# A change to a kernel

A Trainium2 kernel in Tile. Each change is traced through the code before it is run; then its result is given, and at the end why.

## The inputs

From the reference program:

~~~python
D_MODEL = 2048
BATCH = 1
SEQ = 256
DEPTH = 1
MEM_LEN = 256
EPS = 1e-6
SG_CHUNK = 128
SG_GROUPS = 8
SG_WIDTH = D_MODEL // 2
SG_GROUP_DIM = SG_WIDTH // SG_GROUPS
GLA_HEADS = 4
GLA_DK = D_MODEL // 2
GLA_DV = D_MODEL
GLA_HEAD_K = GLA_DK // GLA_HEADS
GLA_HEAD_V = GLA_DV // GLA_HEADS
GLA_GATE_RANK = 16
GLA_TAU = 16.0
GLA_CHUNK = 64
GLA_LOG_DECAY_MIN = -1.0
XA_HEADS = 4
XA_HEAD_DIM = 128
XA_WIDTH = XA_HEADS * XA_HEAD_DIM
D_FF = 5632
CONV_WIDTH = 3
IN_SPLITS = (2 * SG_WIDTH, GLA_DK, GLA_DK, GLA_DV, GLA_DV, GLA_GATE_RANK, D_MODEL, D_MODEL)
N_IN = 2 * SG_WIDTH + 2 * GLA_DK + 2 * GLA_DV + GLA_GATE_RANK + 2 * D_MODEL
kernel_name = 'hybrid_sgmlp_gla_xattn_convffn_block'
_drawn_inputs = setup_inputs
def setup_inputs(seed: int = 0) -> dict:
    key = jax.random.key(seed)
    ks = jax.random.split(key, 32)
    f32 = jnp.float32
    def nrm(k, shape, scale):
        return jax.random.normal(k, shape, f32) * scale
    def gain(k, shape):
        return 1.0 + 0.1 * jax.random.normal(k, shape, f32)
    L, D = DEPTH, D_MODEL
    return {
        'x': nrm(ks[0], (BATCH, SEQ, D), 1.0),
        'mem': nrm(ks[1], (BATCH, MEM_LEN, D), 1.0),
        'pre_norm_mix': gain(ks[2], (L, D)),
        'w_in': nrm(ks[3], (L, D, N_IN), D ** -0.5),
        'sg_ln_g': gain(ks[4], (L, SG_WIDTH)),
        'sg_ln_b': nrm(ks[5], (L, SG_WIDTH), 0.02),
        'sg_w': nrm(ks[6], (L, SG_GROUPS, SG_CHUNK, SG_CHUNK), SG_CHUNK ** -0.5),
        'sg_b': gain(ks[7], (L, SG_GROUPS, SG_CHUNK)),
        'gla_w_gate2': nrm(ks[8], (L, GLA_GATE_RANK, GLA_DK), GLA_GATE_RANK ** -0.5),
        'gla_b_gate': nrm(ks[9], (L, GLA_DK), 0.1),
        'gla_norm_g': gain(ks[10], (L, GLA_HEAD_V)),
        'w_proj_a': nrm(ks[11], (L, SG_WIDTH, D), SG_WIDTH ** -0.5),
        'w_proj_b': nrm(ks[12], (L, GLA_DV, D), GLA_DV ** -0.5),
        'w_out': nrm(ks[13], (L, D, D), D ** -0.5),
        'post_norm_mix': gain(ks[14], (L, D)),
        'pre_norm_xa': gain(ks[15], (L, D)),
        'mem_norm_g': gain(ks[16], (L, D)),
        'xa_wq': nrm(ks[17], (L, D, XA_WIDTH), D ** -0.5),
        'xa_wk': nrm(ks[18], (L, D, XA_WIDTH), D ** -0.5),
        'xa_wv': nrm(ks[19], (L, D, XA_WIDTH), D ** -0.5),
        'xa_wo': nrm(ks[20], (L, XA_WIDTH, D), XA_WIDTH ** -0.5),
        'post_norm_xa': gain(ks[21], (L, D)),
        'pre_norm_ffn': gain(ks[22], (L, D)),
        'ffn_w_up': nrm(ks[23], (L, D, 2 * D_FF), D ** -0.5),
        'ffn_conv_w': nrm(ks[24], (L, CONV_WIDTH, 2 * D_FF), CONV_WIDTH ** -0.5),
        'ffn_conv_b': nrm(ks[25], (L, 2 * D_FF), 0.02),
        'ffn_w_down': nrm(ks[26], (L, D_FF, D), D_FF ** -0.5),
        'post_norm_ffn': gain(ks[27], (L, D)),
    }
def setup_inputs(seed=0):
    import zlib
    import numpy as np
    out = dict(_drawn_inputs(seed))
    spreads = {}
    factors = {'sg_ln_b': 7.495, 'gla_b_gate': 2.765, 'ffn_conv_b': 4.082}
    for name, (base, spread) in spreads.items():
        noise = np.random.default_rng([zlib.crc32(name.encode()), seed]).standard_normal(out[name].shape)
        drawn = base * np.exp(spread * noise) if base else spread * noise
        out[name] = __import__('jax').numpy.asarray(drawn.astype(out[name].dtype))
    for name, factor in factors.items():
        out[name] = (out[name] * factor).astype(out[name].dtype)
    return out
~~~

## The kernel

This version passes the check below. Parts that the changes do not touch are left out, as marked.

~~~python
import math
from contextlib import ExitStack
import numpy as np
import concourse.bass as bass
import concourse.tile as tile
from concourse import mybir
from concourse._compat import with_exitstack
F32 = mybir.dt.float32
F32R = mybir.dt.float32r
AF = mybir.ActivationFunctionType
ALU = mybir.AluOpType
AX = mybir.AxisListType
P = 128
S = 256
NT = S // P
D = 2048
KD = D // P
SGW = 1024
SGG = 8
H = 4
DK = 1024
DV = 2048
HV = DV // H
XW = 512
FF = 5632
# ... lines 26 to 32 stand in the diff
C_SGB = C_CW + 3 * NJ
N_COLS = C_SGB + SGG
K_ID, K_M0, K_M1 = 0, P, 3 * P
N_CONST = 5 * P
@with_exitstack
def block_kernel(ctx: ExitStack, tc: tile.TileContext, a, out):
    nc = tc.nc
    def pool(stack, name, bufs=1, space=None, side=None):
        kw = {"space": space} if space is not None else {}
        if side is not None:
            kw["side"] = side
        return stack.enter_context(tc.tile_pool(name=name, bufs=bufs, **kw))
    const = pool(ctx, "const")
    wpool = pool(ctx, "wpool")
    psum = pool(ctx, "psum", 1, bass.MemoryType.PSUM)
    stat = pool(ctx, "stat", 4)
# ... lines 49 to 106 stand in the diff
            nc.vector.tensor_tensor(out=dst_lo, in0=src, in1=dst_hi.bitcast(F32), op=ALU.subtract)
        else:
# ... lines 109 to 131 stand in the diff
                           scale=cols[:, c0 + k:c0 + k + 1])
    def transp_split(src, t, dst, k0, name):
        tp = aux_psum(name)
        for i in range(4):
            nc.tensor.transpose(tp[:, i * P:(i + 1) * P], src[:, i * P:(i + 1) * P], ident)
        tv = tp.rearrange("p (k c) -> p k c", k=4)
        split_psum(dst[:, k0:k0 + 4, 0, t * P:(t + 1) * P], dst[:, k0:k0 + 4, 1, t * P:(t + 1) * P], tv)
    def load_tok(src, p, tag, name, bufs=2):
        ts = []
        for t in range(NT):
            x = p.tile([P, D], F32, tag=tag, bufs=bufs, name=f"{name}_{t}")
            nc.sync.dma_start(out=x, in_=src[t * P:(t + 1) * P, :])
            ts.append(x)
        return ts
    def bcast(p, src, n, tag, name):
# ... lines 147 to 234 stand in the diff
                        e = EK[:, f, :, :] if which == "k" else E1[:, f, 0:4:2, :]
                        nc.vector.tensor_tensor(
                            out=T[:, fi, 0:S].rearrange("p (a c) -> p a c", a=2),
                            in0=tq.rearrange("p (a c) -> p a c", a=2), in1=e, op=ALU.mult)
                        if which == "k":
                            nc.vector.tensor_tensor(out=T[:, fi, S:S + P], in0=tq[:, 0:P], in1=E1[:, f, 1, :], op=ALU.mult)
                        else:
                            nc.vector.tensor_tensor(out=T[:, fi, S:S + P], in0=tq[:, P:S], in1=E1[:, f, 3, :], op=ALU.mult)
                aps = aux_psum(f"att_{h}")
                for i, c in enumerate((0, P, S)):
# ... lines 245 to 326 stand in the diff
            sp = pool(st, "mg", side="right")
            for n in range(4):
                acc = [None] * NT
                for wm, wp, yT, K in ((a["w_ma"], a["w_pa"], yaT, SGW // P), (a["w_mb"], a["w_pb"], ybT, KD)):
                    ps = tok_block(wm, n, hT, KD, "m")
# ... lines 332 to 338 stand in the diff
                        pr = sp.tile([P, 512], F32, tag="pr", bufs=5, name=f"pr_{n}_{t}")
                        nc.vector.tensor_tensor(out=pr, in0=ps[t], in1=sgs[t], op=ALU.mult)
                        if acc[t] is None:
                            acc[t] = pr
                        else:
                            nc.vector.tensor_tensor(out=pr, in0=pr, in1=acc[t], op=ALU.add)
                            transp_split(pr, t, mT, 4 * n, f"mt_{n}_{t}")
    res = pool(ctx, "res", side="left")
    x3 = [res.tile([P, D], F32, name=f"x3_{t}") for t in range(NT)]
    with ExitStack() as xa:
        yp = pool(xa, "yp1", side="left")
        x2 = [yp.tile([P, D], F32, name=f"x2_{t}") for t in range(NT)]
        memT = yp.tile([P, KD, NT, S], F32R, name="memT")
# ... lines 352 to 361 stand in the diff
        kT = xp.tile([P, H, S], F32, name="kT")
        qT = xp.tile([P, H, S], F32, name="qT")
        vt = xp.tile([P, NT, XW], F32, name="vt")
        def head_feat(w, j, xT, dst, name):
            ps = feat_block(w, j, xT, name)
            tq = xp.tile([P, S], F32, tag="tq", bufs=2, name="tqx")
            nc.scalar.copy(out=tq, in_=ps[:, S:2 * S])
# ... lines 369 to 380 stand in the diff
                    h = 2 * h2 + i
                    nc.tensor.matmul(sps[:, i * S:(i + 1) * S], qT[:, h, t * P:(t + 1) * P], kT[:, h, :],
                                     start=True, stop=True)
# ... lines 384 to 394 stand in the diff
                for i in range(2):
                    nc.vector.tensor_scalar_mul(pn[:, i, :], pn[:, i, :], ri[:, i:i + 1])
                pns.append(pn)
        vps = tok_block(a["xa_wv"], 0, memT, KD, "xv")
        for t in range(NT):
            nc.scalar.copy(out=vt[:, t, :], in_=vps[t])
        oT = xp.tile([P, H, NT, S], F32R, name="oT")
        for h in range(H):
            tp = aux_psum(f"ptp_{h}")
            for m in range(NT):
                for t in range(NT):
                    nc.tensor.transpose(tp[:, (m * NT + t) * P:(m * NT + t + 1) * P],
                                        pns[t * 2 + h // 2][:, h % 2, m * P:(m + 1) * P], ident)
            pT = xp.tile([P, NT, S], F32, tag="pT", bufs=2, name=f"pT_{h}")
            nc.vector.tensor_copy(out=pT, in_=tp.rearrange("p (m s) -> p m s", m=2))
            ops = aux_psum(f"xo_{h}")
            for m in range(NT):
# ... lines 412 to 455 stand in the diff
    return np.ascontiguousarray(
        w.reshape(K // (ku * P), ku, P, N // 512, 512).transpose(3, 0, 2, 1, 4)
    ).reshape(N // 512, K // (ku * P), P, UW)
def _feat_layout(w):
    K, N = w.shape
    ku = UW // P
    return np.ascontiguousarray(
        w.reshape(K // (ku * P), ku, P, N // P, P).transpose(3, 0, 2, 1, 4)
    ).reshape(N // P, K // (ku * P), P, UW)
def _constants():
    i = np.arange(P)
    s, t = i[:, None], i[None, :]
    mid = (((t >= 64) & (s >= 64) & (s <= t)).astype(np.float32)
           - ((t < 64) & (s > t) & (s < 64)).astype(np.float32))
    after = (s > t).astype(np.float32)
    upto = (s <= t).astype(np.float32)
    return np.concatenate([np.eye(P, dtype=np.float32), mid, after, mid, upto], axis=1)
def kernel(**inputs):
# ... lines 474 to 477 left out
    o = np.cumsum([0, 2 * SGW, DK, DK, DV, DV, 16, D, D])
    part = {n: w_in[:, o[i]:o[i + 1]] for i, n in enumerate(("sg", "q", "k", "v", "og", "glr", "ma", "mb"))}
    gate2 = np.zeros((33, DK), np.float32)
    gate2[:16] = w["gla_w_gate2"][0]
    gate2[32] = w["gla_b_gate"][0]
    glr = np.zeros((D, P), np.float32)
    glr[:, :16] = part["glr"]
    def col(v):
        return v.reshape(-1, P).T
    cols = np.concatenate(
# ... lines 488 to 491 left out
        axis=1,
    )
    arrays = {
        "x": w["x"].reshape(S, D),
        "mem": w["mem"].reshape(S, D),
        "cols": cols,
        "kst": _constants(),
        "gate2": gate2,
        "sg_wT": w["sg_w"][0].transpose(2, 0, 1),
        "sg_ln_g": w["sg_ln_g"][0],
        "sg_ln_b": w["sg_ln_b"][0],
        "gla_norm_g": w["gla_norm_g"][0],
# ... lines 504 to 506 left out
        "w_glr": _feat_layout(glr),
        "w_q": _feat_layout(part["q"]),
        "w_k": _feat_layout(part["k"]),
        "xa_wq": _feat_layout(w["xa_wq"][0]),
        "xa_wk": _feat_layout(w["xa_wk"][0]),
        "w_up": _feat_layout(w["ffn_w_up"][0]),
        "w_v": _tok_layout(part["v"]),
        "w_og": _tok_layout(part["og"]),
        "w_sg": _tok_layout(part["sg"]),
        "w_ma": _tok_layout(part["ma"]),
        "w_mb": _tok_layout(part["mb"]),
        "w_pa": _tok_layout(w["w_proj_a"][0]),
        "w_pb": _tok_layout(w["w_proj_b"][0]),
        "w_o": _tok_layout(w["w_out"][0]),
        "xa_wv": _tok_layout(w["xa_wv"][0]),
        "xa_wo": _tok_layout(w["xa_wo"][0]),
        "w_dn": _tok_layout(w["ffn_w_down"][0]),
# ... lines 524 to 530 left out
    out = nc.dram_tensor("out_0", (S, D), F32, kind="ExternalOutput").ap()
# ... lines 532 to 535 left out
~~~

## The check

Each version is built for the chip and then run in the instruction-level simulator with its race detector on. The run must end, and the outputs must be finite and agree with the reference within bounds. A version can fail by a data race, a semaphore race, a deadlock, NaN or inf, wrong values, a read of memory that it has not written, or a refusal by the build. The simulator fills memory that was never written with NaN and refuses most reads of bytes that still belong to an earlier tile. Tile gives a tile its slot at its first write; tiles of one tag take their slots in the order in which the code first writes them, while other ready work may be reordered; a deadlock over slots is found when the kernel is built.

## Change 1, to the kernel above

~~~diff
--- before.py
+++ after.py
@@ -26,7 +26,8 @@
 KF = FF // P
 NJ = 2 * KF
 EPS = 1e-6
-UW = 1024
+UW = 2048
+HW = 1024
 C_MIX, C_XA, C_MEM, C_FFN = 0, KD, 2 * KD, 3 * KD
 C_CB = 4 * KD
 C_CW = C_CB + NJ
@@ -49,58 +50,95 @@
     cols = const.tile([P, N_COLS], F32, name="cols")
     kst = const.tile([P, N_CONST], F32, name="kst")
     neg_half = const.tile([P, 2], F32, name="neg_half")
+    ones = const.tile([P, P], F32, name="ones")
     nc.gpsimd.memset(neg_half, -0.5)
+    nc.gpsimd.memset(ones, 1.0)
     ident = kst[:, K_ID:K_ID + P]
     def mm_psum(name):
         return psum.tile([P, 512], F32, tag="mm", bufs=6, name=name)
     def aux_psum(name):
         return psum.tile([P, 512], F32, tag="aux", bufs=2, name=name)
-    def split_unit(src):
-        raw = wpool.tile([P, UW], F32, tag="raw", bufs=6, name="raw")
-        nc.sync.dma_start(out=raw, in_=src)
-        hi = wpool.tile([P, UW], F32R, tag="hi", bufs=3, name="hi")
-        lo = wpool.tile([P, UW], F32R, tag="lo", bufs=3, name="lo")
+    def split_half(raw):
+        hi = wpool.tile([P, HW], F32R, tag="hi", bufs=4, name="hi")
+        lo = wpool.tile([P, HW], F32R, tag="lo", bufs=4, name="lo")
         nc.scalar.copy(out=hi, in_=raw)
         nc.vector.tensor_tensor(out=lo, in0=raw, in1=hi.bitcast(F32), op=ALU.subtract)
         return hi, lo
-    def tok_block(w, n, xT, K, name):
+    def load_raw(src):
+        raw = wpool.tile([P, UW], F32, tag="raw", bufs=3, name="raw")
+        nc.sync.dma_start(out=raw, in_=src)
+        return [raw[:, i * HW:(i + 1) * HW] for i in range(UW // HW)]
+    def pieces(w, n, nu):
+        for u in range(nu):
+            for half in load_raw(w[n, u]):
+                yield split_half(half)
+    def tok_mm(ps, xT, k, t, wh, wl, first, last):
+        xh = xT[:, k, 0, t * P:(t + 1) * P]
+        xl = xT[:, k, 1, t * P:(t + 1) * P]
+        nc.tensor.matmul(ps, xh, wh, start=first, stop=False)
+        nc.tensor.matmul(ps, xl, wh, start=False, stop=False)
+        nc.tensor.matmul(ps, xh, wl, start=False, stop=last)
+    def tok_block(w, n, xT, K, name, srcs=None):
         ps = [mm_psum(f"{name}_{n}_{t}") for t in range(NT)]
-        ku = UW // 512
-        for u in range(K // ku):
-            hi, lo = split_unit(w[n, u])
-            for kk in range(ku):
-                k = u * ku + kk
-                wh = hi[:, kk * 512:(kk + 1) * 512]
-                wl = lo[:, kk * 512:(kk + 1) * 512]
-                for t in range(NT):
-                    xh = xT[:, k, 0, t * P:(t + 1) * P]
-                    xl = xT[:, k, 1, t * P:(t + 1) * P]
-                    nc.tensor.matmul(ps[t], xh, wh, start=k == 0, stop=False)
-                    nc.tensor.matmul(ps[t], xl, wh, start=False, stop=False)
-                    nc.tensor.matmul(ps[t], xh, wl, start=False, stop=k == K - 1)
+        kp = HW // 512
+        for i, (hi, lo) in enumerate(srcs if srcs is not None else pieces(w, n, K * 512 // UW)):
+            for kk in range(kp):
+                k = i * kp + kk
+                c = slice(kk * 512, (kk + 1) * 512)
+                for t in range(NT):
+                    tok_mm(ps[t], xT, k, t, hi[:, c], lo[:, c], k == 0, k == K - 1)
         return ps
+    def feat_piece(ps, xT, i, hi, lo):
+        kp = HW // P
+        for kk in range(kp):
+            k = i * kp + kk
+            c = slice(kk * P, (kk + 1) * P)
+            big = (ps, hi[:, c], xT[:, k, :, :])
+            small = (ps[:, S:2 * S], lo[:, c], xT[:, k, 0, :])
+            if k < KD - 1:
+                nc.tensor.matmul(*big, start=k == 0, stop=False)
+                nc.tensor.matmul(*small, start=False, stop=False)
+            else:
+                nc.tensor.matmul(*small, start=False, stop=False)
+                nc.tensor.matmul(*big, start=False, stop=True)
     def feat_block(w, j, xT, name):
         ps = mm_psum(f"{name}_{j}")
-        ku = UW // P
-        for u in range(KD // ku):
-            hi, lo = split_unit(w[j, u])
-            for kk in range(ku):
-                k = u * ku + kk
-                big = (ps, hi[:, kk * P:(kk + 1) * P], xT[:, k, :, :])
-                small = (ps[:, S:2 * S], lo[:, kk * P:(kk + 1) * P], xT[:, k, 0, :])
-                if k < KD - 1:
-                    nc.tensor.matmul(*big, start=k == 0, stop=False)
-                    nc.tensor.matmul(*small, start=False, stop=False)
-                else:
-                    nc.tensor.matmul(*small, start=False, stop=False)
-                    nc.tensor.matmul(*big, start=False, stop=True)
+        for i, (hi, lo) in enumerate(pieces(w, j, KD * P // UW)):
+            feat_piece(ps, xT, i, hi, lo)
         return ps
-    def rstd_of(ss, eps_scale, name):
+    def feat_pair(w, js, xT, name):
+        pss = [mm_psum(f"{name}_{j}") for j in js]
+        raws = [load_raw(w[j, 0]) for j in js]
+        for i in range(UW // HW):
+            for ps, raw in zip(pss, raws):
+                feat_piece(ps, xT, i, *split_half(raw[i]))
+        return pss
+    def rstd_of(ss, scale, name, out_=None):
         ms = stat.tile([P, 1], F32, tag="ms", name=f"ms_{name}")
-        nc.vector.tensor_scalar(out=ms, in0=ss, scalar1=eps_scale, scalar2=EPS, op0=ALU.mult, op1=ALU.add)
-        r = stat.tile([P, 1], F32, tag="rs", name=f"rs_{name}")
+        nc.vector.tensor_scalar(out=ms, in0=ss, scalar1=scale, scalar2=EPS, op0=ALU.mult, op1=ALU.add)
+        r = stat.tile([P, 1], F32, tag="rs", name=f"rs_{name}") if out_ is None else out_
         nc.gpsimd.tensor_tensor(out=r, in0=ms, in1=neg_half[:, 0:1], op=ALU.pow)
         return r
+    def row_rstd(xs, p, name):
+        rs = []
+        for t in range(NT):
+            ss4 = stat.tile([P, 4], F32, tag="ss4", name=f"ss4_{name}_{t}")
+            for n in range(4):
+                junk = p.tile([P, 512], F32, tag="junk", bufs=2, name=f"jk_{name}")
+                nc.scalar.activation(out=junk, in_=xs[t][:, n * 512:(n + 1) * 512], func=AF.Square,
+                                     accum_out=ss4[:, n:n + 1])
+            ss = stat.tile([P, 1], F32, tag="ss", name=f"ss_{name}_{t}")
+            nc.vector.reduce_sum(out=ss, in_=ss4, axis=AX.X)
+            r = const.tile([P, 1], F32, name=f"r_{name}_{t}")
+            rs.append(rstd_of(ss, 1.0 / D, f"{name}_{t}", r))
+        return rs
+    def row_bcast(rs, dst, name):
+        tp = aux_psum(f"rb_{name}")
+        for t in range(NT):
+            dg = stat.tile([P, P], F32, tag="dg", bufs=2, name=f"dg_{name}_{t}")
+            nc.vector.tensor_scalar_mul(dg, ident, rs[t])
+            nc.tensor.matmul(tp[:, t * P:(t + 1) * P], ones, dg, start=True, stop=True)
+        nc.scalar.copy(out=dst, in_=tp[:, 0:S])
     def split_psum(dst_hi, dst_lo, src, scale=None):
         if scale is None:
             nc.scalar.copy(out=dst_hi, in_=src)
@@ -109,23 +147,14 @@
             nc.scalar.activation(out=dst_hi, in_=src, func=AF.Copy, scale=scale)
             nc.vector.scalar_tensor_tensor(
                 out=dst_lo, in0=src, scalar=scale, in1=dst_hi.bitcast(F32), op0=ALU.mult, op1=ALU.subtract)
-    def norm_T(xs, c0, dst, name):
-        dgs = []
-        for t in range(NT):
-            ss = stat.tile([P, 1], F32, tag="ss", name=f"ss_{name}_{t}")
-            junk = dst[:, t * 4:(t + 1) * 4].rearrange("p a b c -> p (a b c)")
-            nc.scalar.activation(out=junk, in_=xs[t], func=AF.Square, accum_out=ss)
-            r = rstd_of(ss, 1.0 / D, f"{name}_{t}")
-            dg = stat.tile([P, P], F32, tag="dg", name=f"dg_{name}_{t}")
-            nc.vector.tensor_scalar_mul(dg, ident, r)
-            dgs.append(dg)
+    def gain_T(xs, c0, dst, name):
         for k2 in range(KD // 2):
-            tp = aux_psum(f"ntp_{name}_{k2}")
+            tp = mm_psum(f"ntp_{name}_{k2}")
             for kk in range(2):
                 for t in range(NT):
                     k = 2 * k2 + kk
-                    nc.tensor.matmul(tp[:, (kk * NT + t) * P:(kk * NT + t + 1) * P],
-                                     xs[t][:, k * P:(k + 1) * P], dgs[t], start=True, stop=True)
+                    nc.tensor.transpose(tp[:, (kk * NT + t) * P:(kk * NT + t + 1) * P],
+                                        xs[t][:, k * P:(k + 1) * P], ident)
             for kk in range(2):
                 k = 2 * k2 + kk
                 split_psum(dst[:, k, 0, :], dst[:, k, 1, :], tp[:, kk * S:(kk + 1) * S],
@@ -147,88 +176,202 @@
         b = p.tile([P, n], F32, tag=tag, name=name)
         nc.sync.dma_start(out=b, in_=src.partition_broadcast(P))
         return b
-    def post_norm(w, xT, K, xs, gbc, ygs, p, name):
+    def post_norm(w, xT, K, xs, gbc, ygs, p, name, groups, done=None):
         ss4 = [stat.tile([P, 4], F32, tag="ss4", name=f"ss4_{name}_{t}") for t in range(NT)]
-        for n in range(4):
-            ps = tok_block(w, n, xT, K, name)
-            for t in range(NT):
-                sl = slice(n * 512, (n + 1) * 512)
-                junk = p.tile([P, 512], F32, tag="junk", bufs=2, name=f"jk_{name}")
-                nc.scalar.activation(out=junk, in_=ps[t], func=AF.Square, accum_out=ss4[t][:, n:n + 1])
-                nc.vector.tensor_tensor(out=ygs[t][:, sl], in0=ps[t], in1=gbc[:, sl], op=ALU.mult)
-        outs = []
-        for t in range(NT):
+        def leave(ps, n, t):
+            sl = slice(n * 512, (n + 1) * 512)
+            junk = p.tile([P, 512], F32, tag="junk", bufs=2, name=f"jk_{name}")
+            nc.scalar.activation(out=junk, in_=ps, func=AF.Square, accum_out=ss4[t][:, n:n + 1])
+            nc.vector.tensor_tensor(out=ygs[t][:, sl], in0=ps, in1=gbc[:, sl], op=ALU.mult)
+        def finish(t):
             ss = stat.tile([P, 1], F32, tag="ss", name=f"ssy_{name}_{t}")
             nc.vector.reduce_sum(out=ss, in_=ss4[t], axis=AX.X)
             r = rstd_of(ss, 1.0 / D, f"y{name}_{t}")
-            nc.vector.scalar_tensor_tensor(
-                out=ygs[t], in0=ygs[t], scalar=r, in1=xs[t], op0=ALU.mult, op1=ALU.add)
-            outs.append(ygs[t])
-        return outs
+            for n in range(4):
+                sl = slice(n * 512, (n + 1) * 512)
+                nc.vector.scalar_tensor_tensor(
+                    out=ygs[t][:, sl], in0=ygs[t][:, sl], scalar=r, in1=xs[t][:, sl], op0=ALU.mult, op1=ALU.add)
+                if done is not None:
+                    done(t, sl)
+        for ns in groups:
+            last = 3 in ns
+            if len(ns) == 1:
+                ps = tok_block(w, ns[0], xT, K, name)
+                for t in range(NT):
+                    leave(ps[t], ns[0], t)
+                if last:
+                    for t in range(NT):
+                        finish(t)
+            else:
+                held = [list(pieces(w, n, K * 512 // UW)) for n in ns]
+                for t in range(NT):
+                    for n, hl in zip(ns, held):
+                        ps = mm_psum(f"{name}_{n}_{t}")
+                        for k in range(K):
+                            hi, lo = hl[k // 2]
+                            c = slice(k % 2 * 512, (k % 2 + 1) * 512)
+                            tok_mm(ps, xT, k, t, hi[:, c], lo[:, c], k == 0, k == K - 1)
+                        leave(ps, n, t)
+                    if last:
+                        finish(t)
     mt = ctx.enter_context(ExitStack())
     with ExitStack() as mix:
         mp = pool(mix, "mp", side="left")
         hT = mp.tile([P, KD, NT, S], F32R, name="hT")
+        yaT = mp.tile([P, SGW // P, NT, S], F32R, name="yaT")
+        gl = mix.enter_context(ExitStack())
+        ep = pool(gl, "gexp", side="right")
+        E1 = ep.tile([P, 8, 4, P], F32, name="E1")
+        EK = ep.tile([P, 8, 2, P], F32, name="EK")
+        rbc = ep.tile([P, S], F32, name="rbc")
+        glr = ep.tile([33, S], F32, name="glr")
+        gate2 = ep.tile([33, DK], F32, name="gate2")
+        kr = ep.tile([P, 4, P], F32R, name="kr")
         with ExitStack() as st:
-            sp = pool(st, "sp0", side="right")
-            xs = load_tok(a["x"], sp, "x0", "x0")
-            nc.sync.dma_start(out=cols, in_=a["cols"])
-            nc.sync.dma_start(out=kst, in_=a["kst"])
-            norm_T(xs, C_MIX, hT, "mix")
-        ybT = mp.tile([P, KD, NT, S], F32R, name="ybT")
-        with ExitStack() as st:
-            gp = pool(st, "gla", side="right")
-            qk = st.enter_context(ExitStack())
-            ep = pool(qk, "gexp", side="right")
-            gate2 = ep.tile([33, DK], F32, name="gate2")
+            sp = pool(st, "sg", side="right")
+            bst = [sp.tile([P, 2, 6], F32, tag="bst", bufs=2, name=f"bst_{t}") for t in range(NT)]
+            vv = [sp.tile([P, SGW], F32, tag="vv", bufs=2, name=f"vv_{t}") for t in range(NT)]
+            uu = [sp.tile([P, SGW], F32, tag="uu", bufs=2, name=f"uu_{t}") for t in range(NT)]
+            sgw = sp.tile([P, SGG, P], F32, name="sgw")
+            with ExitStack() as st2:
+                xp0 = pool(st2, "sp0", side="right")
+                def first_raw(u, i):
+                    raw = xp0.tile([P, HW], F32, tag="raw0", bufs=4, name="raw0")
+                    nc.sync.dma_start(out=raw, in_=a["w_sg"][2, u, :, i * HW:(i + 1) * HW])
+                    return raw
+                xh = [[xp0.tile([P, HW], F32, name=f"x0_{t}_{i}") for i in range(2)] for t in range(NT)]
+                def load_x(i):
+                    for t in range(NT):
+                        nc.sync.dma_start(out=xh[t][i], in_=a["x"][t * P:(t + 1) * P, i * HW:(i + 1) * HW])
+                nc.sync.dma_start(out=kst, in_=a["kst"])
+                nc.sync.dma_start(out=cols, in_=a["cols"])
+                raws = [first_raw(0, 0)]
+                load_x(0)
+                raws.append(first_raw(0, 1))
+                load_x(1)
+                raws += [first_raw(1, 0), first_raw(1, 1)]
+                def first_pieces():
+                    for r in raws:
+                        yield split_half(r)
+                    for u in (2, 3):
+                        for half in load_raw(a["w_sg"][2, u]):
+                            yield split_half(half)
+                class XV:
+                    def __init__(self, t):
+                        self.t = t
+                    def __getitem__(self, ix):
+                        c = ix[1]
+                        i = c.start // HW
+                        return xh[self.t][i][ix[0], c.start - i * HW:c.stop - i * HW]
+                xv = [XV(t) for t in range(NT)]
+                gain_T(xv, C_MIX, hT, "mix")
+                ps = tok_block(a["w_sg"], 2, hT, KD, "sg", first_pieces())
+                rs = row_rstd(xv, xp0, "mix")
+                row_bcast(rs, rbc, "mix")
             nc.sync.dma_start(out=gate2, in_=a["gate2"])
-            gnbc = bcast(gp, a["gla_norm_g"], HV, "gnbc", "gnbc")
+            nc.sync.dma_start(out=sgw, in_=a["sg_wT"])
+            nc.gpsimd.affine_select(
+                out=sgw, in_=sgw, pattern=[[0, SGG], [1, P]], compare_op=ALU.is_ge,
+                fill=0.0, base=0, channel_multiplier=-1)
+            lng = bcast(sp, a["sg_ln_g"], SGW, "lng", "lng")
+            lnb = bcast(sp, a["sg_ln_b"], SGW, "lnb", "lnb")
+            def sg_v(ps, n):
+                for t in range(NT):
+                    sl = slice((n - 2) * 512, (n - 1) * 512)
+                    nc.scalar.activation(out=vv[t][:, sl], in_=ps[t], func=AF.Gelu, scale=rs[t])
+                    nc.vector.bn_stats(out=bst[t][:, n - 2, :], in_=vv[t][:, sl])
+            def sg_u(ps, n):
+                for t in range(NT):
+                    nc.scalar.activation(out=uu[t][:, n * 512:(n + 1) * 512], in_=ps[t], func=AF.Gelu, scale=rs[t])
+            sg_v(ps, 2)
+            sg_v(tok_block(a["w_sg"], 3, hT, KD, "sg"), 3)
+            for t in range(NT):
+                mv = stat.tile([P, 2], F32, tag="mv", name=f"mv_{t}")
+                nc.vector.bn_aggr(out=mv, in_=bst[t])
+                r = rstd_of(mv[:, 1:2], 1.0, f"ln_{t}")
+                nc.vector.tensor_scalar(out=vv[t], in0=vv[t], scalar1=mv[:, 0:1], scalar2=r,
+                                        op0=ALU.subtract, op1=ALU.mult)
+                nc.vector.tensor_tensor(out=vv[t], in0=vv[t], in1=lng, op=ALU.mult)
+                nc.vector.tensor_tensor(out=vv[t], in0=vv[t], in1=lnb, op=ALU.add)
             ps = feat_block(a["w_glr"], 0, hT, "glr")
-            glr = ep.tile([33, S], F32, name="glr")
-            tmpg = ep.tile([32, S], F32, name="tmpg")
+            tmpg = sp.tile([32, S], F32, name="tmpg")
             nc.scalar.copy(out=tmpg, in_=ps[0:32, S:2 * S])
-            nc.vector.tensor_tensor(out=glr[0:32, :], in0=ps[0:32, 0:S], in1=tmpg, op=ALU.add)
+            nc.vector.tensor_tensor(out=tmpg, in0=ps[0:32, 0:S], in1=tmpg, op=ALU.add)
+            nc.vector.tensor_tensor(out=glr[0:32, :], in0=tmpg, in1=rbc[0:32, :], op=ALU.mult)
             nc.vector.memset(glr[32:33, :], 1.0)
-            E1 = ep.tile([P, 8, 4, P], F32, name="E1")
-            EK = ep.tile([P, 8, 2, P], F32, name="EK")
+            sg_u(tok_block(a["w_sg"], 0, hT, KD, "sg"), 0)
             with ExitStack() as st2:
                 lp = pool(st2, "lp", side="right")
-                la = lp.tile([P, NT * 2, 512], F32, name="la")
-                mn = lp.tile([P, NT * 2, 512], F32, name="mn")
+                nc.scalar.copy(out=kr, in_=kst[:, K_M0:K_M0 + 4 * P].rearrange("p (a c) -> p a c", a=4))
+                lh = lp.tile([P, NT * 2, 512], F32R, name="lh")
+                ll = lp.tile([P, NT * 2, 512], F32R, name="ll")
+                las, mns = [], []
                 for t in range(NT):
                     for n in range(2):
-                        i = t * 2 + n
-                        gps = mm_psum(f"gate_{i}")
+                        gps = aux_psum(f"gate_{t}_{n}")
                         nc.tensor.matmul(gps, glr[:, t * P:(t + 1) * P], gate2[:, n * 512:(n + 1) * 512],
                                          start=True, stop=True)
-                        nc.scalar.activation(out=la[:, i, :], in_=gps, func=AF.Abs)
-                        nc.vector.tensor_scalar_min(mn[:, i, :], gps, 0.0)
-                nc.scalar.activation(out=la, in_=la, func=AF.Exp, scale=-1.0)
-                nc.scalar.activation(out=la, in_=la, func=AF.Ln, bias=1.0)
-                nc.vector.tensor_tensor(out=la, in0=mn, in1=la, op=ALU.subtract)
-                nc.vector.tensor_scalar(out=la, in0=la, scalar1=1.0 / 16.0, scalar2=-1.0, op0=ALU.mult, op1=ALU.max)
+                        la = lp.tile([P, 512], F32, tag="la", bufs=4, name="la")
+                        mn = lp.tile([P, 512], F32, tag="mn", bufs=4, name="mn")
+                        nc.scalar.activation(out=la, in_=gps, func=AF.Abs)
+                        nc.vector.tensor_scalar_min(mn, gps, 0.0)
+                        las.append(la)
+                        mns.append(mn)
+                for la in las:
+                    nc.scalar.activation(out=la, in_=la, func=AF.Exp, scale=-1.0)
+                for la in las:
+                    nc.scalar.activation(out=la, in_=la, func=AF.Ln, bias=1.0)
+                for i, (la, mn) in enumerate(zip(las, mns)):
+                    nc.vector.tensor_tensor(out=la, in0=mn, in1=la, op=ALU.subtract)
+                    nc.vector.tensor_scalar(out=la, in0=la, scalar1=1.0 / 16.0, scalar2=-1.0,
+                                            op0=ALU.mult, op1=ALU.max)
+                    nc.scalar.copy(out=lh[:, i, :], in_=la)
+                    nc.vector.tensor_tensor(out=ll[:, i, :], in0=la, in1=lh[:, i, :].bitcast(F32), op=ALU.subtract)
                 for f in range(8):
-                    eps_ = aux_psum(f"cum_{f}")
+                    cps = aux_psum(f"cum_{f}")
                     for t in range(NT):
-                        nc.tensor.matmul(
-                            eps_[:, t * S:(t + 1) * S],
-                            la[:, t * 2 + f // 4, (f % 4) * P:(f % 4 + 1) * P],
-                            kst[:, K_M0 + t * 2 * P:K_M0 + (t + 1) * 2 * P],
-                            start=True, stop=True)
-                    nc.scalar.activation(out=E1[:, f, :, :], in_=eps_.rearrange("p (a c) -> p a c", a=4), func=AF.Exp)
+                        i, c = t * 2 + f // 4, slice((f % 4) * P, (f % 4 + 1) * P)
+                        for part in (lh, ll):
+                            nc.tensor.matmul(cps[:, t * S:(t + 1) * S], part[:, i, c], kr[:, 2 * t:2 * t + 2, :],
+                                             start=part is lh, stop=part is ll)
+                    nc.scalar.activation(out=E1[:, f, :, :], in_=cps.rearrange("p (a c) -> p a c", a=4), func=AF.Exp)
                     nc.scalar.activation(out=EK[:, f, :, :],
-                                         in_=eps_.rearrange("p (a b c) -> p a b c", a=2, b=2)[:, :, 0, :],
+                                         in_=cps.rearrange("p (a b c) -> p a b c", a=2, b=2)[:, :, 0, :],
                                          func=AF.Exp, scale=-1.0)
-            ATs = []
+                    for t in range(NT):
+                        rb = rbc[:, t * P:(t + 1) * P]
+                        for e in (E1[:, f, 2 * t, :], E1[:, f, 2 * t + 1, :], EK[:, f, t, :]):
+                            nc.vector.tensor_tensor(out=e, in0=e, in1=rb, op=ALU.mult)
+            sg_u(tok_block(a["w_sg"], 1, hT, KD, "sg"), 1)
+            for n in (0, 1):
+                for t in range(NT):
+                    sps = aux_psum(f"sps_{n}_{t}")
+                    for i in range(4):
+                        g = n * 4 + i
+                        nc.tensor.matmul(sps[:, i * P:(i + 1) * P], sgw[:, g, :], vv[t][:, g * P:(g + 1) * P],
+                                         start=True, stop=True)
+                    ya = sp.tile([P, 512], F32, tag="ya", bufs=2, name=f"ya_{n}_{t}")
+                    for i in range(4):
+                        g = n * 4 + i
+                        nc.vector.scalar_tensor_tensor(
+                            out=ya[:, i * P:(i + 1) * P], in0=sps[:, i * P:(i + 1) * P],
+                            scalar=cols[:, C_SGB + g:C_SGB + g + 1], in1=uu[t][:, g * P:(g + 1) * P],
+                            op0=ALU.add, op1=ALU.mult)
+                    transp_split(ya, t, yaT, 4 * n, f"yat_{n}_{t}")
+        ap_ = pool(mix, "atp", side="left")
+        gnbc = bcast(ap_, a["gla_norm_g"], HV, "gnbc", "gnbc")
+        ATs = []
+        with ExitStack() as st:
+            qp = pool(st, "qkp", side="right")
             for h in range(H):
-                QT = ep.tile([P, 2, S + P], F32, tag="QT", bufs=2, name=f"QT_{h}")
-                KT = ep.tile([P, 2, S + P], F32, tag="KT", bufs=2, name=f"KT_{h}")
+                QT = qp.tile([P, 2, S + P], F32, tag="QT", bufs=2, name=f"QT_{h}")
+                KT = qp.tile([P, 2, S + P], F32, tag="KT", bufs=2, name=f"KT_{h}")
                 for fi in range(2):
                     f = 2 * h + fi
                     for which, w, T in (("k", a["w_k"], KT), ("q", a["w_q"], QT)):
                         sc = 1.0 if which == "k" else 1.0 / 16.0
                         ps = feat_block(w, f, hT, which)
-                        tq = ep.tile([P, S], F32, tag="tq", bufs=2, name="tq")
+                        tq = qp.tile([P, S], F32, tag="tq", bufs=2, name="tq")
                         nc.scalar.activation(out=tq, in_=ps[:, S:2 * S], func=AF.Copy, scale=sc)
                         nc.vector.scalar_tensor_tensor(
                             out=tq, in0=ps[:, 0:S], scalar=sc, in1=tq, op0=ALU.mult, op1=ALU.add)
@@ -245,82 +388,43 @@
                     for kk in range(2):
                         nc.tensor.matmul(aps[:, i * P:(i + 1) * P], KT[:, kk, c:c + P], QT[:, kk, c:c + P],
                                          start=kk == 0, stop=kk == 1)
-                AT = gp.tile([P, 3, P], F32, tag="AT", bufs=4, name=f"AT_{h}")
+                AT = qp.tile([P, 3, P], F32, tag="AT", bufs=2, name=f"AT_{h}")
                 nc.scalar.copy(out=AT, in_=aps[:, 0:3 * P].rearrange("p (a c) -> p a c", a=3))
                 nc.gpsimd.affine_select(
                     out=AT[:, 0:2, :], in_=AT[:, 0:2, :], pattern=[[0, 2], [1, P]], compare_op=ALU.is_ge,
                     fill=0.0, base=0, channel_multiplier=-1)
-                ATs.append(AT)
-            qk.close()
+                AS = ap_.tile([P, 2, 3, P], F32R, name=f"AS_{h}")
+                split_psum(AS[:, 0, :, :], AS[:, 1, :, :], AT)
+                ATs.append(AS)
+        gl.close()
+        bp = pool(mix, "ybp", side="left")
+        ybT = bp.tile([P, KD, NT, S], F32R, name="ybT")
+        with ExitStack() as st:
+            gp = pool(st, "gla", side="right")
             for h in range(H):
                 vps = tok_block(a["w_v"], h, hT, KD, "v")
                 vs = []
                 for t in range(NT):
-                    v = gp.tile([P, HV], F32, tag="v", bufs=4, name=f"v_{h}_{t}")
-                    nc.scalar.copy(out=v, in_=vps[t])
+                    v = gp.tile([P, 2, HV], F32R, tag="v", bufs=4, name=f"v_{h}_{t}")
+                    split_psum(v[:, 0, :], v[:, 1, :], vps[t], scale=rs[t])
                     vs.append(v)
                 ogps = tok_block(a["w_og"], h, hT, KD, "og")
                 for t in range(NT):
                     g = gp.tile([P, HV], F32, tag="g", bufs=3, name=f"g_{h}_{t}")
-                    nc.scalar.activation(out=g, in_=ogps[t], func=AF.Silu)
+                    nc.scalar.activation(out=g, in_=ogps[t], func=AF.Silu, scale=rs[t])
                     nc.vector.tensor_tensor(out=g, in0=g, in1=gnbc, op=ALU.mult)
                     ops = aux_psum(f"o_{h}_{t}")
-                    if t == 0:
-                        nc.tensor.matmul(ops, ATs[h][:, 0, :], vs[0], start=True, stop=True)
-                    else:
-                        nc.tensor.matmul(ops, ATs[h][:, 2, :], vs[0], start=True, stop=False)
-                        nc.tensor.matmul(ops, ATs[h][:, 1, :], vs[1], start=False, stop=True)
+                    terms = [(0, 0)] if t == 0 else [(2, 0), (1, 1)]
+                    mms = [(ATs[h][:, ia, b, :], vs[sb][:, iv, :])
+                           for b, sb in terms for ia, iv in ((0, 0), (1, 0), (0, 1))]
+                    for i, (l, r) in enumerate(mms):
+                        nc.tensor.matmul(ops, l, r, start=i == 0, stop=i == len(mms) - 1)
                     yb = gp.tile([P, HV], F32, tag="yb", bufs=3, name=f"yb_{h}_{t}")
                     ss = stat.tile([P, 1], F32, tag="ss", name=f"sso_{h}_{t}")
                     nc.scalar.activation(out=yb, in_=ops, func=AF.Square, accum_out=ss)
                     r = rstd_of(ss, 1.0 / HV, f"o_{h}_{t}")
                     nc.vector.scalar_tensor_tensor(out=yb, in0=ops, scalar=r, in1=g, op0=ALU.mult, op1=ALU.mult)
                     transp_split(yb, t, ybT, 4 * h, f"ybt_{h}_{t}")
-        yp_ = pool(mix, "yap", side="left")
-        yaT = yp_.tile([P, SGW // P, NT, S], F32R, name="yaT")
-        with ExitStack() as st:
-            sp = pool(st, "sg", side="right")
-            sgw = sp.tile([P, SGG, P], F32, name="sgw")
-            nc.sync.dma_start(out=sgw, in_=a["sg_wT"])
-            nc.gpsimd.affine_select(
-                out=sgw, in_=sgw, pattern=[[0, SGG], [1, P]], compare_op=ALU.is_ge,
-                fill=0.0, base=0, channel_multiplier=-1)
-            lng = bcast(sp, a["sg_ln_g"], SGW, "lng", "lng")
-            lnb = bcast(sp, a["sg_ln_b"], SGW, "lnb", "lnb")
-            vv = [sp.tile([P, SGW], F32, tag="vv", bufs=2, name=f"vv_{t}") for t in range(NT)]
-            uu = [sp.tile([P, SGW], F32, tag="uu", bufs=2, name=f"uu_{t}") for t in range(NT)]
-            bst = [sp.tile([P, 2, 6], F32, tag="bst", bufs=2, name=f"bst_{t}") for t in range(NT)]
-            for n in (2, 3):
-                ps = tok_block(a["w_sg"], n, hT, KD, "sg")
-                for t in range(NT):
-                    nc.scalar.activation(out=vv[t][:, (n - 2) * 512:(n - 1) * 512], in_=ps[t], func=AF.Gelu)
-                    nc.vector.bn_stats(out=bst[t][:, n - 2, :], in_=vv[t][:, (n - 2) * 512:(n - 1) * 512])
-            for t in range(NT):
-                mv = stat.tile([P, 2], F32, tag="mv", name=f"mv_{t}")
-                nc.vector.bn_aggr(out=mv, in_=bst[t])
-                r = rstd_of(mv[:, 1:2], 1.0, f"ln_{t}")
-                nc.vector.tensor_scalar(out=vv[t], in0=vv[t], scalar1=mv[:, 0:1], scalar2=r,
-                                        op0=ALU.subtract, op1=ALU.mult)
-                nc.vector.tensor_tensor(out=vv[t], in0=vv[t], in1=lng, op=ALU.mult)
-                nc.vector.tensor_tensor(out=vv[t], in0=vv[t], in1=lnb, op=ALU.add)
-            for n in (0, 1):
-                ps = tok_block(a["w_sg"], n, hT, KD, "sg")
-                for t in range(NT):
-                    nc.scalar.activation(out=uu[t][:, n * 512:(n + 1) * 512], in_=ps[t], func=AF.Gelu)
-                for t in range(NT):
-                    sps = aux_psum(f"sps_{n}_{t}")
-                    for i in range(4):
-                        g = n * 4 + i
-                        nc.tensor.matmul(sps[:, i * P:(i + 1) * P], sgw[:, g, :], vv[t][:, g * P:(g + 1) * P],
-                                         start=True, stop=True)
-                    ya = sp.tile([P, 512], F32, tag="ya", bufs=2, name=f"ya_{n}_{t}")
-                    for i in range(4):
-                        g = n * 4 + i
-                        nc.vector.scalar_tensor_tensor(
-                            out=ya[:, i * P:(i + 1) * P], in0=sps[:, i * P:(i + 1) * P],
-                            scalar=cols[:, C_SGB + g:C_SGB + g + 1], in1=uu[t][:, g * P:(g + 1) * P],
-                            op0=ALU.add, op1=ALU.mult)
-                    transp_split(ya, t, yaT, 4 * n, f"yat_{n}_{t}")
         mpool = pool(mt, "mtp", side="right")
         mT = mpool.tile([P, KD, NT, S], F32R, name="mT")
         with ExitStack() as st:
@@ -332,7 +436,7 @@
                     sgs = []
                     for t in range(NT):
                         sg = sp.tile([P, 512], F32, tag="sgm", bufs=3, name=f"sgm_{n}_{t}")
-                        nc.scalar.activation(out=sg, in_=ps[t], func=AF.Sigmoid)
+                        nc.scalar.activation(out=sg, in_=ps[t], func=AF.Sigmoid, scale=rs[t])
                         sgs.append(sg)
                     ps = tok_block(wp, n, yT, K, "p")
                     for t in range(NT):
@@ -352,10 +456,13 @@
         with ExitStack() as st:
             sp = pool(st, "sp1", side="right")
             gbc = bcast(yp, a["post_norm_mix"], D, "gbc", "gbc_mix")
+            ms = load_tok(a["mem"], sp, "xin", "mem")
+            rm = row_rstd(ms, yp, "mem")
+            for t in range(NT):
+                nc.vector.tensor_scalar_mul(ms[t], ms[t], rm[t])
+            gain_T(ms, C_MEM, memT, "mem")
             xs = load_tok(a["x"], sp, "xr", "xr")
-            ms = load_tok(a["mem"], sp, "xin", "mem")
-            norm_T(ms, C_MEM, memT, "mem")
-            post_norm(a["w_o"], mT, KD, xs, gbc, x2, yp, "mix")
+            post_norm(a["w_o"], mT, KD, xs, gbc, x2, yp, "mix", [(0,), (1,), (2,), (3,)])
         mt.close()
         xp = pool(xa, "xa", side="right")
         hT = xp.tile([P, KD, NT, S], F32R, name="h2T")
@@ -369,12 +476,14 @@
             nc.vector.tensor_tensor(out=dst[:, j, :], in0=ps[:, 0:S], in1=tq, op=ALU.add)
         for j in range(H):
             head_feat(a["xa_wk"], j, memT, kT, "xk")
-        norm_T(x2, C_XA, hT, "xa")
+        gain_T(x2, C_XA, hT, "xa")
+        rx = row_rstd(x2, yp, "xa")
         for j in range(H):
             head_feat(a["xa_wq"], j, hT, qT, "xq")
         pns = []
-        sc = 128 ** -0.5
         for t in range(NT):
+            rsc = stat.tile([P, 1], F32, tag="rsc", name="rsc")
+            nc.vector.tensor_scalar_mul(rsc, rx[t], 128 ** -0.5)
             for h2 in range(2):
                 sps = aux_psum(f"sc_{t}_{h2}")
                 for i in range(2):
@@ -384,11 +493,11 @@
                 sv = sps.rearrange("p (h m) -> p h m", h=2)
                 mx = stat.tile([P, 2], F32, tag="mx", name="mx")
                 nc.vector.reduce_max(out=mx, in_=sv, axis=AX.X)
-                nc.vector.tensor_scalar_mul(mx, mx, -sc)
+                nc.vector.tensor_scalar(out=mx, in0=mx, scalar1=rsc, scalar2=-1.0, op0=ALU.mult, op1=ALU.mult)
                 pn = xp.tile([P, 2, S], F32, tag="pn", bufs=4, name=f"pn_{t}_{h2}")
                 sm = stat.tile([P, 2], F32, tag="sm", name="sm")
                 for i in range(2):
-                    nc.scalar.activation(out=pn[:, i, :], in_=sv[:, i, :], func=AF.Exp, scale=sc,
+                    nc.scalar.activation(out=pn[:, i, :], in_=sv[:, i, :], func=AF.Exp, scale=rsc,
                                          bias=mx[:, i:i + 1], accum_out=sm[:, i:i + 1])
                 ri = stat.tile([P, 2], F32, tag="ri", name="ri")
                 nc.vector.reciprocal(out=ri, in_=sm)
@@ -412,44 +521,49 @@
                 nc.tensor.matmul(ops[:, 0:S], vt[:, m, h * P:(h + 1) * P], pT[:, m, :], start=m == 0, stop=m == NT - 1)
             split_psum(oT[:, h, 0, :], oT[:, h, 1, :], ops[:, 0:S])
         gbc = bcast(yp, a["post_norm_xa"], D, "gbc", "gbc_xa")
-        post_norm(a["xa_wo"], oT, H, x2, gbc, x3, yp, "xa")
+        post_norm(a["xa_wo"], oT, H, x2, gbc, x3, yp, "xa", [(0,), (1,), (2, 3)])
     with ExitStack() as ff:
         fp = pool(ff, "ff", side="right")
         act = fp.tile([P, KF, NT, S], F32R, name="act")
         with ExitStack() as up:
             hp = pool(up, "hp", side="left")
             hT = hp.tile([P, KD, NT, S], F32R, name="h3T")
-            norm_T(x3, C_FFN, hT, "ffn")
+            rb3 = hp.tile([P, S], F32, name="rb3")
+            gain_T(x3, C_FFN, hT, "ffn")
             tp_ = pool(up, "tp_", side="right")
-            for i in range(KF):
-                cs = []
-                for j in (i, KF + i):
-                    ps = feat_block(a["w_up"], j, hT, "up")
-                    hd = tp_.tile([P, S + 2], F32, tag="hd", bufs=3, name="hd")
-                    cv = tp_.tile([P, S], F32, tag="cv", bufs=4, name="cv")
-                    lo_ = tp_.tile([P, S], F32, tag="lo_", bufs=2, name="lo_")
-                    nc.gpsimd.memset(hd[:, 0:2], 0.0)
-                    nc.scalar.copy(out=lo_, in_=ps[:, S:2 * S])
-                    nc.vector.tensor_tensor(out=hd[:, 2:], in0=ps[:, 0:S], in1=lo_, op=ALU.add)
-                    w0 = C_CW + 3 * j
-                    nc.scalar.activation(out=cv, in_=hd[:, 2:], func=AF.Identity,
-                                         scale=cols[:, w0 + 2:w0 + 3], bias=cols[:, C_CB + j:C_CB + j + 1])
-                    nc.vector.scalar_tensor_tensor(out=cv, in0=hd[:, 1:S + 1], scalar=cols[:, w0 + 1:w0 + 2],
-                                                   in1=cv, op0=ALU.mult, op1=ALU.add)
-                    nc.vector.scalar_tensor_tensor(out=cv, in0=hd[:, 0:S], scalar=cols[:, w0:w0 + 1],
-                                                   in1=cv, op0=ALU.mult, op1=ALU.add)
-                    cs.append(cv)
-                gl = tp_.tile([P, S], F32, tag="gl", bufs=2, name="gl")
-                nc.scalar.activation(out=gl, in_=cs[0], func=AF.Gelu_apprx_tanh)
-                nc.vector.tensor_tensor(out=gl, in0=gl, in1=cs[1], op=ALU.mult)
-                split_psum(act[:, i, 0, :], act[:, i, 1, :], gl)
+            def conv(ps, j):
+                hd = tp_.tile([P, S + 2], F32, tag="hd", bufs=2, name="hd")
+                cv = tp_.tile([P, S], F32, tag="cv", bufs=3, name="cv")
+                lo_ = tp_.tile([P, S], F32, tag="lo_", bufs=2, name="lo_")
+                nc.gpsimd.memset(hd[:, 0:2], 0.0)
+                nc.scalar.copy(out=lo_, in_=ps[:, S:2 * S])
+                nc.vector.tensor_tensor(out=lo_, in0=ps[:, 0:S], in1=lo_, op=ALU.add)
+                nc.vector.tensor_tensor(out=hd[:, 2:], in0=lo_, in1=rb3, op=ALU.mult)
+                w0 = C_CW + 3 * j
+                nc.scalar.activation(out=cv, in_=hd[:, 2:], func=AF.Identity,
+                                     scale=cols[:, w0 + 2:w0 + 3], bias=cols[:, C_CB + j:C_CB + j + 1])
+                nc.vector.scalar_tensor_tensor(out=cv, in0=hd[:, 1:S + 1], scalar=cols[:, w0 + 1:w0 + 2],
+                                               in1=cv, op0=ALU.mult, op1=ALU.add)
+                nc.vector.scalar_tensor_tensor(out=cv, in0=hd[:, 0:S], scalar=cols[:, w0:w0 + 1],
+                                               in1=cv, op0=ALU.mult, op1=ALU.add)
+                return cv
+            def glu(i, cs):
+                gt = tp_.tile([P, S], F32, tag="gl", bufs=2, name="gl")
+                nc.scalar.activation(out=gt, in_=cs[0], func=AF.Gelu_apprx_tanh)
+                nc.vector.tensor_tensor(out=gt, in0=gt, in1=cs[1], op=ALU.mult)
+                split_psum(act[:, i, 0, :], act[:, i, 1, :], gt)
+            pss = feat_pair(a["w_up"], (0, KF), hT, "up")
+            row_bcast(row_rstd(x3, tp_, "ffn"), rb3, "ffn")
+            glu(0, [conv(pss[0], 0), conv(pss[1], KF)])
+            for i in range(1, KF):
+                glu(i, [conv(feat_block(a["w_up"], j, hT, "up"), j) for j in (i, KF + i)])
         with ExitStack() as dn:
             yp = pool(dn, "yp2", side="left")
             gbc = bcast(yp, a["post_norm_ffn"], D, "gbc", "gbc_ffn")
             y = [yp.tile([P, D], F32, name=f"y_{t}") for t in range(NT)]
-            post_norm(a["w_dn"], act, KF, x3, gbc, y, yp, "ffn")
-            for t in range(NT):
-                nc.sync.dma_start(out=out[t * P:(t + 1) * P, :], in_=y[t])
+            def store(t, sl):
+                nc.sync.dma_start(out=out[t * P:(t + 1) * P, sl], in_=y[t][:, sl])
+            post_norm(a["w_dn"], act, KF, x3, gbc, y, yp, "ffn", [(0,), (1,), (2,), (3,)], store)
 def _tok_layout(w):
     K, N = w.shape
     ku = UW // 512
~~~

### Trace

1. Hunks in order.
 - `UW = 2048`, `HW = 1024`: unit and half-unit sizes.
 - Helpers: `ones`; `raw` 3 x 8 KiB, `hi`/`lo` 4 x 4 KiB each; `load_raw`, `pieces`, `tok_mm`, `feat_piece`, `feat_pair`, `row_rstd`, `row_bcast`.
 - `norm_T` becomes `gain_T`, with transposes into `mm` banks; the row scale is applied later.
 - `post_norm`: `groups`, `finish`, `done`.
 - Mix: spatial gate first, pools `gexp`, `sg`, `sp0`, `lp`, `atp`, `qkp`, `ybp`; F32R splits for decay sums, AT and v.
 - Sigmoid gets `scale=rs[t]`; `mem` is scaled in place; attention uses `rsc`.
 - `xa_wo` uses group (2, 3). FFN gets `rb3` and `conv`/`glu`; stores go slice by slice.

2. Do the layouts still match the loops? `_tok_layout` has ku = 4. For D = 2048 there are 4 units, and `K * 512 // UW` = 4. For `w_pa` K = 1024 gives 2, for `xa_wo` K = 512 gives 1, for `w_dn` K = 5632 gives 11. Each unit yields two halves of two k. First piece: k = 0, 1; a middle piece i = 4: k = 8, 9; last i = 7: k = 14, 15, so `k == K - 1` fires. For `w_dn`, 22 pieces end at k = 43. `_feat_layout` has ku = 16 and one unit; `feat_piece` i = 0 covers k 0..7 and i = 1 covers 8..15. Indices agree.

3. Does the opening unit use its own source properly? `first_raw` loads (0,0), (0,1), (1,0), (1,1) into four `raw0` slots. `first_pieces` then takes u = 2, 3 through `load_raw`. That is eight pieces, in order. `XV.__getitem__` for k = 8 has c.start = 1024, i = 1, range 0..128; for n = 3 in `row_rstd`, start 1536 gives i = 1, 512..1024. No slice crosses a half. `kst` is loaded by DMA before the first transpose reads `ident`.

4. Can slots deadlock? In `post_norm` for `xa`, `held` has two lists of two pieces: four `hi` and four `lo`, exactly `bufs=4`, with two raw tiles of three. k = 0..3 indexes `hl[k // 2]` as 0, 0, 1, 1. Earlier holders are consumed by matmuls already written in the code, so the four slots come free. In `feat_pair`, two raws of three are held, pieces alternate, and each is consumed before the next request. `ps` of `sg` n = 2 holds two of six `mm` banks while `row_bcast` uses `aux`. No cycle appears.

5. Is PSUM accumulation sound? In the cumulative sums, each t runs `start=part is lh`, `stop=part is ll`. For t = 1 the start clears bits over the bank, but the t = 0 columns have finished; the Trainium skill's PSUM page says that the bits are cleared, not the data. `row_bcast` likewise writes two disjoint, complete groups. In `feat_piece`, `big` with `start=k == 0` covers all 512 columns before `small` adds to the upper 256. `tok_mm` starts only on k = 0 with its first product.

6. Does the moved norm reach every consumer? `gain_T` writes x times gain. Token blocks `w_sg`, `w_v`, `w_og`, `w_ma` and `w_mb` all take `scale=rs[t]`. The `glr` block is multiplied by `rbc[0:32, :]`, and the bias row 32 stays 1. q and k get it through the exponentials: for t = 0, E1 0 and 1 and EK 0; for t = 1, E1 2 and 3 and EK 1. The third k block reads `tq[:, 0:P]` with E1 1, token block 0; the third q block reads `tq[:, P:S]` with E1 3, block 1. Every factor is applied once.

7. `row_bcast`: ones transposed times diag(r) gives r[n] in every row. It writes 0:S and `tp[:, 0:S]` is copied. `rb3` is written before `conv(pss[0], 0)` reads it, and multiplies before the convolution shifts, so the norm belongs to the right token. `mem` is scaled by `rm[t]` before `gain_T`, hence once.

8. Attention: q carries no norm, scores are raw, `rsc` = rx / sqrt(128) is positive, the bias is -max * rsc, and `scale=rsc`. The softmax is the same. `rsc` is a [P, 1] fp32 operand on both engines, which is legal.

9. AT and v splits: products hi·hi, lo·hi, hi·lo per block; t = 1 pairs (2, v0) and (1, v1), six matmuls, starting at i = 0 and stopping at i = 5. `AS` is in `atp` on the left and outlives `qkp` and `gl.close()`. `kr` holds 0 and ±1, so its single copy loses nothing. The `AT` triangle applies to blocks 0 and 1 only, as needed.

10. `finish(t)` comes after all four `ss4` columns of t: for `xa`, n = 0, 1 precede and 2, 3 follow for the same t. `done` stores a slice after its final write. In single-n groups, `3 in ns` fires on the last group.

11. Names: `gl` in the mix is a stack and the FFN tile is now `gt`. Pools close last-opened-first on each side; `gl.close()` comes after `qkp` ends.

12. Space, FFN up phase, in bytes. wpool 24576 + 16384 + 16384 = 57344. const: 1696 + 2560 + 32 + 512 + 256 = 5056. stat: 9 small tags x 128 + 1024 = 2176. `x3` 16384, `act` 90112, h3T and `rb3` 33792. `tp_`: hd 2112, cv 3072, lo_ 2048, gl 2048, junk 4096 = 13376. Sum 218240, or 213.1 KiB.

13. Opening phase: 64576 base, mp 49152, gexp 32768, sg 33920 if reserved in full, sp0 36864: 217280. Phase `lp`: 64576 + 49152 + 32768 + 33920 + 32768 = 213184. The Trainium skill puts usable SBUF at about 208 KiB (212992) after the 16 KiB descriptor scratch, and 224 KiB without it (229376). The builder's construction stands in left-out lines, so whether the scratch is reserved is not shown. Every printed DMA is on `nc.sync`, and that path needs no software descriptor ring in SBUF. The sums fit the physical 224 KiB but exceed 208 KiB.

14. Does the printed code hint at the limit? `hd` goes from 3 to 2 and `cv` from 4 to 3 while junk is added, so the phase was sized on purpose, but that is weak evidence. The question stays open.

15. Weighing: indices, slots, accumulation flags and scaling all close. The one fault that could be met is H, through the totals in steps 12 and 13, and it depends on an unseen reservation. The riskiest new access otherwise is the four held `hi`/`lo` pairs, closed by `bufs=4`. The forecast leans to a pass, with a refusal for space as the main alternative.

Verdict before the run: it passes the check (chance of passing: 62 in 100).

### Result

The version was refused by the build.

~~~text
ValueError: Not enough space for pool "sp0" with 36 kb per partition, max_allocated=0 in MemoryType.SB. There was 31.65625 kb per partition left
  Pool allocated at kernel.py:45
  line 647, in kernel: block_kernel(tc, aps, out)
~~~

## Trying a fix

Steps 12 and 13 found it: `sp0` wants 36 KiB with 31.65625 left, so the limit is 212832 bytes. Opening, `lp` and FFN-up phases exceed it by 4448, 352 and 5408. Dropping one 8192-byte `raw` slot of the always-open `wpool` mends all three.

~~~diff
--- before.py
+++ after.py
@@ -66,5 +66,5 @@
         return hi, lo
     def load_raw(src):
-        raw = wpool.tile([P, UW], F32, tag="raw", bufs=3, name="raw")
+        raw = wpool.tile([P, UW], F32, tag="raw", bufs=2, name="raw")
         nc.sync.dma_start(out=raw, in_=src)
         return [raw[:, i * HW:(i + 1) * HW] for i in range(UW // HW)]
~~~

The opening, `lp` and FFN-up totals become 209088, 204992 and 210048 bytes, all under 212832; the merge and attention phases fall from 209984 to 201792. `feat_pair` now holds exactly both `raw` slots, and its splits release them without a third request, so no slot cycle appears. A numerical or race fault that the refusal hid is the remaining risk, judged modest because the trace closes those points. Chance of passing: 84 in 100.

The patched version passed the check.

The run confirms that, with two `raw` slots, every pool fits and the check passes; the `lp` and FFN-up overflows were never shown by a message, and the patched version was not run on a chip. The figure 212832 is the hand count of the open pools plus the free space in the message. It lies 160 bytes under 208 KiB (212992), a difference that the message does not explain. The three totals before the patch exceed both figures, and the three after it lie below both. The patch cures the fault. It gives up the third `raw` slot, so in `feat_pair` no further unit can load until one held unit is split. Moving the `raw0` halves into `raw` slots would mend only the opening.

## Why change 1 failed

The rule comes from the Trainium skill's SBUF page: about 208 KiB per partition is usable on trn2, once the descriptor scratch is subtracted. Every open pool is charged in full, at its tags' `bufs`, whether or not its tiles are live together.

Before the change `wpool` took 49152 bytes, its `raw` being six slots of 4 KiB. `norm_T` put its junk in `dst`, so the FFN phase came to 207136.

On a chip. The build refuses this version, so no program exists and nothing reaches a chip.

The trace in hindsight. Step 13 went wrong. Its totals, 217280 and 213184, recount correctly and exceed 212992, yet it kept 229376 open as the possible limit, because "Every printed DMA is on `nc.sync`". That assumed the descriptor scratch is reserved only where a software-generated DMA is used. The SBUF page subtracts the 16 KiB without that condition.

Step 12's 218240 also recounts, and was left without a verdict.

Step 14 called the smaller `hd` and `cv` "weak evidence" and did not compute the old phase. That phase left 5856 bytes under 208 KiB, while the change adds 11104 net.

Step 15 named H but ranked it below a pass. By the same count the patched version has none of the three overflows.

To carry over. When a change enlarges a pool or changes which pools are open together, add up every phase in bytes against 208 KiB, with the 16 KiB scratch subtracted even if all printed DMAs are on `nc.sync`. A total above that is a refusal by the build.
